# A change to a kernel

A Trainium2 kernel in Tile for eight cores. Each change is traced through the code before it is run; then its result is given, and at the end why.

## The inputs

From the reference program:

~~~python
D_MODEL = 1024
BATCH = 1
SEQ = 512
DEPTH = 1
GRID_W = 64
CTX_LEN = 256
N_HEADS = 8
N_KV_HEADS = 2
HEAD_DIM = 128
ATTN_DIM = N_HEADS * HEAD_DIM
KV_DIM = N_KV_HEADS * HEAD_DIM
Q_BLOCK = 128
ROPE_THETA = 10000.0
ROPE_AXIS_DIM = HEAD_DIM // 2
SSM_DIM = 512
SSM_GROUP = 16
N_SSM_GROUPS = SSM_DIM // SSM_GROUP
SSM_STATE = 64
N_DIRECTIONS = 2
DT_MIN = 1e-3
DT_MAX = 1e-1
N_BRANCHES = 2
Q_END = ATTN_DIM
K_END = Q_END + KV_DIM
V_END = K_END + KV_DIM
U_END = V_END + SSM_DIM
D_IN = U_END + N_BRANCHES * D_MODEL
D_FF = 2816
CONV_W = 3
N_MOD = 6
EPS = 1e-6
kernel_name = 'hybrid_s5_gqa_convffn_dit_prefix'
~~~

## The kernel

This version passes the check below. Parts that the changes do not touch are left out, as marked.

~~~python
import math
import ml_dtypes
import numpy as np
import concourse.bass as bass
import concourse.tile as tile
from concourse import mybir
from concourse.kernels.custom_comms.mesh import (
    tile_mesh_alltoall_device,
    tile_mesh_einops_device,
)
BF = mybir.dt.bfloat16
F32 = mybir.dt.float32
HF = mybir.dt.float16
ALU = mybir.AluOpType
ACT = mybir.ActivationFunctionType
AX = mybir.AxisListType.X
GROUPS = [list(range(8))]
EIGHT = ("core_a", "core_b", "hbm")
EPS = 1e-6
QS = math.sqrt(128.0)
RND = 12582912.0
def input_shard_spec():
# ... lines 23 to 39 left out
def _rope_tables():
    inv = 10000.0 ** (-np.arange(0, 64, 2, dtype=np.float64) / 64.0)
    t = np.arange(512)
    ang = np.concatenate([(t // 64)[:, None] * inv, (t % 64)[:, None] * inv], axis=-1)
    cos, sin = np.cos(ang), np.sin(ang)
    c = np.repeat(cos, 2, axis=1)
    s = np.stack([-sin, sin], axis=-1).reshape(512, 128)
    both = np.stack([c, s], axis=1)
    return both.reshape(4, 128, 2, 128).transpose(1, 0, 2, 3).astype(np.float16)
def _ssm_index_table():
    k = np.zeros((128, 114), np.float32)
    i9, i8 = np.arange(9), np.arange(8)
    k[:64, 0:9] = i9
    k[64:, 0:9] = 8 - i9
    k[:64, 9:17] = 7 - i8
    k[64:, 9:17] = i8
    k[:, 17] = 1.0
    k[:, 18:114] = 8.0 * np.arange(96)
    return k
class InOrder:
    def __init__(self, tc, engine):
        self.tc, self.engine = tc, engine
    def __getattr__(self, name):
        call = getattr(self.engine, name)
        def issue(*args, **kwargs):
            return self.tc.keep_in_program_order(call(*args, **kwargs))
        return issue
def kernel(tc, ins, outs):
    nc = tc.nc
    V, S, G, T = nc.vector, nc.scalar, nc.gpsimd, nc.tensor
    sp = nc.sync
    Vo, So, Go, To, spo = (InOrder(tc, e) for e in (V, S, G, T, sp))
# ... lines 72 to 79 left out
    ):
        def wt(name, shape, dt=BF, tag=None):
            return W.tile(shape, dt, name=name, tag=tag or name)
        def bank(dt=F32, tag="b", bufs=2):
            return PS.tile([128, 512 if dt == F32 else 1024], dt, name=tag, tag=tag, bufs=bufs)
        def sbank(dt=F32):
            return bank(dt, "s", 2)
        def gather(dst, src, pat="R p f -> S p R f", stream=None):
            tile_mesh_einops_device(tc, dst, src, repeat=pat, replica_groups=GROUPS, stream=stream)
        warm = wt("warm", [128, 2], F32)
# ... lines 90 to 96 left out
        ident = cst[:, 114:178].bitcast(BF)
        idh = wt("idh", [128, 128], HF)
        lam = wt("lam", [128, 2, 4])
        rope = wt("rope", [128, 4, 2, 128], HF)
# ... lines 101 to 109 left out
        S.dma_start(out=cc[:, 0:1], in_=ins["c"][:, :].rearrange("o p -> p o"))
        S.dma_start(out=cc[:, 1:2], in_=ins["c_ctx"][:].unsqueeze(1))
# ... lines 112 to 133 left out
        idf = wt("idf", [128, 128], F32)
        onesf = wt("onesf", [128, 128], F32)
# ... lines 136 to 146 left out
        E = [wt(f"E{i}", [128, 4, 17, 16]) for i in range(2)]
# ... lines 148 to 163 left out
        Vo.tensor_scalar(out=th2[:], in0=th2[:], scalar1=0.5, scalar2=0.5, op0=ALU.mult, op1=ALU.add)
        Vo.tensor_tensor(out=sc2[:], in0=th2[:], in1=cc[:], op=ALU.mult)
# ... lines 166 to 174 left out
        wg = wt("wg", [128, 8, 256])
# ... lines 176 to 178 left out
        xo = wt("xo", [128, 4, 128])
        wo = wt("wo", [128, 8, 128])
        wup = wt("wup", [128, 8, 2, 352])
# ... lines 182 to 199 left out
        cwr = wt("cwr", [8, 352])
# ... lines 201 to 203 left out
        fw = wt("fw", [128, 1])
# ... lines 205 to 215 left out
        def rsqrt(dst, src, n, eng=G):
            eng.tensor_scalar(out=dst, in0=src, scalar1=n * EPS, scalar2=None, op0=ALU.add)
            nh = neghalf[:, 0:src.shape[1]] if len(src.shape) == 2 else neghalf[:, 0:src.shape[1] * src.shape[2]].rearrange("p (a b) -> p a b", a=src.shape[1])
            eng.tensor_tensor(out=dst, in0=dst, in1=nh, op=ALU.pow)
# ... lines 220 to 222 left out
        def square(j):
            sq = TMP.tile([128, 1024], BF, name="sq", tag="pb" if j in (1, 4) else "pn")
            xj = xin[j // 2][:, j % 2, :]
            if j in (1, 4):
                Vo.scalar_tensor_tensor(out=sq[:], in0=xj, scalar=1.0, in1=xj, op0=ALU.mult, op1=ALU.mult, accum_out=ss1[:, j:j + 1])
            else:
                So.activation(sq[:], xj, ACT.Square, accum_out=ss1[:, j:j + 1])
        def scale_x(j):
            Vo.tensor_scalar(out=xn[j // 2][:, j % 2, :], in0=xin[j // 2][:, j % 2, :], scalar1=r1[:, j:j + 1], scalar2=32.0, op0=ALU.mult, op1=ALU.mult)
# ... lines 232 to 244 left out
        Vo.tensor_tensor(out=den[:], in0=lam[:, 0, :], in1=lam[:, 0, :], op=ALU.mult)
        Vo.tensor_tensor(out=t4[:], in0=lam[:, 1, :], in1=lam[:, 1, :], op=ALU.mult)
        Vo.tensor_tensor(out=f1[:], in0=lam[:, 1, :], in1=dts[:], op=ALU.mult)
        Vo.tensor_tensor(out=lr[:], in0=lam[:, 0, :], in1=dts[:], op=ALU.mult)
        Vo.tensor_scalar(out=f1[:], in0=f1[:], scalar1=1.0 / (2 * math.pi), scalar2=None, op0=ALU.mult)
        Vo.tensor_tensor(out=den[:], in0=den[:], in1=t4[:], op=ALU.add)
        Vo.tensor_scalar(out=rnd[:, :, 0], in0=f1[:], scalar1=RND, scalar2=RND, op0=ALU.add, op1=ALU.subtract)
        Vo.tensor_tensor(out=kl[:, :, 0:18], in0=kvb[:, :, 0:18], in1=lr[:].unsqueeze(2).broadcast_to([128, 4, 18]), op=ALU.mult)
        Vo.tensor_scalar(out=kl[:, :, 18], in0=lr[:], scalar1=8.0, scalar2=None, op0=ALU.mult)
        Vo.tensor_tensor(out=f1[:], in0=f1[:], in1=rnd[:, :, 0], op=ALU.subtract)
        Vo.reciprocal(out=den[:], in_=den[:])
        Vo.tensor_tensor(out=ang[:], in0=kvb, in1=f1[:].unsqueeze(2).broadcast_to([128, 4, 114]), op=ALU.mult)
        square(2)
        square(3)
        rsqrt(r1[:, 2:4], ss1[:, 2:4], 1024, Go)
        So.activation(mg[:], kl[:], ACT.Exp)
        So.activation(D0[:, :, 1:96], mg[:, :, 18:19].broadcast_to([128, 4, 95]), ACT.Copy)
        angf = ang[:].rearrange("p a b -> p (a b)")
        Vo.tensor_scalar(out=rnd[:].rearrange("p a b -> p (a b)"), in0=angf, scalar1=RND, scalar2=RND, op0=ALU.add, op1=ALU.subtract)
# ... lines 264 to 268 left out
        Vo.tensor_tensor(out=ang[:], in0=ang[:], in1=rnd[:], op=ALU.subtract)
        sn = wt("sn", [128, 4, 114], F32)
        cm1 = wt("cm1", [128, 4, 114], F32)
        cs = wt("cs", [128, 4, 114], F32)
        So.activation(sn[:], ang[:], ACT.Sin, scale=6.2831850)
        So.activation(cm1[:], ang[:], ACT.Sin, scale=3.1415925)
        scale_x(2)
        scale_x(3)
        tv = sbank(BF)
        To.transpose(tv[:, 0:64], vecs[:], ident[0:64, 0:64])
        vt = wt("vt", [128, 64], F32)
        Vo.tensor_copy(vt[:], tv[:, 0:64])
        tl2 = sbank(BF)
        for i in range(2):
            To.transpose(tl2[:, 64 + 64 * i:128 + 64 * i], Cn[i][:].rearrange("p d n -> p (d n)"), ident[0:64, 0:64])
        CT = wt("CT", [128, 4, 4, 16], F32)
        So.activation(CT[:, 0:2].rearrange("p a b c -> p (a b c)"), tl2[:, 64:192], ACT.Copy)
        So.activation(CT[:, 2:4].rearrange("p a b c -> p (a b c)"), tl2[:, 64:192], ACT.Copy, scale=-1.0)
        Vo.tensor_reduce(out=red1[:].rearrange("p a b -> p (a b)"), in_=mr1[:].rearrange("p r f -> p f r"), axis=AX, op=ALU.add)
        Vo.tensor_tensor(out=red1[:], in0=red1[:], in1=vt[:, 0:16].unsqueeze(2).broadcast_to([128, 16, 2]), op=ALU.add)
        Vo.scalar_tensor_tensor(out=A1[:], in0=red1[:, 8:16, :], scalar=1.0, in1=vt[:, 48:56].unsqueeze(2).broadcast_to([128, 8, 2]), op0=ALU.add, op1=ALU.mult)
        tpc = PS.tile([128, 2048], HF, name="tpc", tag="sc", bufs=2)
        for k in range(8):
            tp = bank(HF) if k % 4 < 2 else sbank(HF)
            for j in range(4):
                To.transpose(tp[:, j * 128:(j + 1) * 128], xn[j // 2][:, j % 2, k * 128:(k + 1) * 128], idh[:])
# ... lines 295 to 301 left out
        for k in range(8):
            So.activation(hT[:, k, 512:768], tpc[:, k * 256:(k + 1) * 256], ACT.Identity, bias=red1[:, k, 1:2], scale=A1[:, k, 1:2])
        qkT = wt("qkT", [128, 4, 2, 2, 128], HF)
        def rope_table(i):
            qv = qkw[:, i].rearrange("p (a b) -> p a b", b=2)[:, :, ::-1]
            Go.tensor_tensor(out=qkT[:, :, 0, i, :], in0=rope[:, :, 0, :], in1=qkw[:, i].unsqueeze(1).broadcast_to([128, 4, 128]), op=ALU.mult)
            Go.tensor_tensor(out=qkT[:, :, 1, i, :].rearrange("p j (a b) -> p j a b", b=2), in0=rope[:, :, 1, :].rearrange("p j (a b) -> p j a b", b=2),
                             in1=qv.unsqueeze(1).broadcast_to([128, 4, 64, 2]), op=ALU.mult)
        rope_table(1)
        Pre = wt("Pre", [128, 4, 18], F32)
        Pim = wt("Pim", [128, 4, 18], F32)
        Vo.scalar_tensor_tensor(out=cm1[:], in0=cm1[:], scalar=-2.0, in1=cm1[:], op0=ALU.mult, op1=ALU.mult)
        Vo.tensor_tensor(out=Pim[:], in0=mg[:, :, 0:18], in1=sn[:, :, 0:18], op=ALU.mult)
        Vo.tensor_scalar(out=cs[:], in0=cm1[:], scalar1=1.0, scalar2=None, op0=ALU.add)
        Vo.tensor_tensor(out=Pre[:], in0=mg[:, :, 0:18], in1=cs[:, :, 0:18], op=ALU.mult)
        nr = wt("nr", [128, 4], F32)
# ... lines 318 to 322 left out
        Vo.tensor_tensor(out=nr[:], in0=mg[:, :, 17], in1=cm1[:, :, 17], op=ALU.mult)
        Vo.tensor_scalar(out=t4c[:], in0=mg[:, :, 17], scalar1=-1.0, scalar2=None, op0=ALU.add)
        Vo.tensor_tensor(out=nr[:], in0=nr[:], in1=t4c[:], op=ALU.add)
        Vo.tensor_tensor(out=t4b[:], in0=ni, in1=lam[:, 1, :], op=ALU.mult)
        Vo.tensor_tensor(out=fim[:], in0=ni, in1=lam[:, 0, :], op=ALU.mult)
        Vo.tensor_tensor(out=fre[:], in0=nr[:], in1=lam[:, 0, :], op=ALU.mult)
        Vo.tensor_tensor(out=t4c[:], in0=nr[:], in1=lam[:, 1, :], op=ALU.mult)
        Vo.tensor_tensor(out=fre[:], in0=fre[:], in1=t4b[:], op=ALU.add)
        Vo.tensor_tensor(out=fim[:], in0=fim[:], in1=t4c[:], op=ALU.subtract)
        Vo.tensor_tensor(out=fre[:], in0=fre[:], in1=den[:], op=ALU.mult)
        Vo.tensor_tensor(out=fim[:], in0=fim[:], in1=den[:], op=ALU.mult)
        def cmul(eng, ore, oim, ar, ai, br, bi, shape, ta, tb):
            eng.tensor_tensor(out=ta, in0=ar, in1=br, op=ALU.mult)
            eng.tensor_tensor(out=tb, in0=ai, in1=bi, op=ALU.mult)
            eng.tensor_tensor(out=ore, in0=ta, in1=tb, op=ALU.subtract)
            eng.tensor_tensor(out=ta, in0=ar, in1=bi, op=ALU.mult)
            eng.tensor_tensor(out=tb, in0=ai, in1=br, op=ALU.mult)
            eng.tensor_tensor(out=oim, in0=ta, in1=tb, op=ALU.add)
        Bb = wt("Bb", [128, 2, 4, 16], F32)
        sh = [128, 4, 16]
        tbb = wt("tbb", [128, 2, 4, 16], F32, tag="tbb")
        cmul(Vo, Bb[:, 0], Bb[:, 1], fre[:].unsqueeze(2).broadcast_to(sh), fim[:].unsqueeze(2).broadcast_to(sh), Bn[0][:], Bn[1][:], sh, tbb[:, 0], tbb[:, 1])
        rope_table(0)
        tcx = wt("tcx", [128, 2, 4, 9, 16], F32, tag="wmodA")
        sh9 = [128, 4, 9, 16]
        cxr, cxi = (t[:, :, 0:9].unsqueeze(3).broadcast_to(sh9) for t in (Pre, Pim))
        ctr, cti, ctrn, ctin = (CT[:, i].unsqueeze(2).broadcast_to(sh9) for i in range(4))
        lo, hi = slice(0, 64), slice(64, 128)
        def half_steps(i, op):
            return ((E[i][lo, :, 8:17, :], tcx[lo, 0], tcx[lo, 1], op), (E[i][hi, :, 0:9, :], tcx[hi, 0], tcx[hi, 1], op))
# ... lines 353 to 356 left out
        def cx_step(n=1):
            for _ in range(n):
                o, a, b, op = next(cx_steps)
                Go.tensor_tensor(out=o, in0=a, in1=b, op=op)
        def gate(i, pg):
            for k in range(8):
                To.matmul(pg, wg[:, k, i * 128:(i + 1) * 128], hT[:, k, 0:512], start=(k == 0), stop=(k == 7))
            So.activation(tg[:, i, :], pg, ACT.Tanh, scale=0.5)
        def qkv(j):
            pq = pqs[j]
            h0 = 0 if j < 4 else 1
            for k in range(8):
                To.matmul(pq[:, 128 * h0:384], hT[:, k, j * 128:(j + 1) * 128], wqkv[:, k, 128 * h0:384], start=(k == 0), stop=(k == 7))
        def sums(j):
            for h in range(0 if j < 4 else 1, 2):
                sq2 = TMP.tile([128, 128], BF, name="sq2")
                So.activation(sq2[:], pqs[j][:, h * 128:(h + 1) * 128], ACT.Square, accum_out=ssq[:, j, h:h + 1])
        def norm_factors(j0):
            h0 = 0 if j0 < 4 else 1
            rsqrt(rqk[:, j0:j0 + 2, h0:2], ssq[:, j0:j0 + 2, h0:2], 128, Go)
        def values(j):
            So.activation(vsb[:, j, :], pqs[j][:, 256:384], ACT.Copy)
        def scale_qk(j):
            for h in range(2):
                So.activation(qkn[:, j, h], pqs[j][:, h * 128:(h + 1) * 128], ACT.Copy, scale=rqk[:, j, h:h + 1])
        def rope_norm(j):
            if j < 4:
                rt = TMP.tile([128, 2, 128], HF, name="rt", tag="rt")
                rt2 = TMP.tile([128, 2, 128], HF, name="rt2", tag="rt2")
                Vo.tensor_tensor(out=rt[:], in0=qkn[:, j], in1=qkT[:, j, 0], op=ALU.mult)
                Vo.tensor_tensor(out=rt2[:].rearrange("p h (a b) -> p h a b", b=2), in0=qkn[:, j].rearrange("p h (a b) -> p h a b", b=2)[:, :, :, ::-1],
                                 in1=qkT[:, j, 1].rearrange("p h (a b) -> p h a b", b=2), op=ALU.mult)
                Vo.tensor_tensor(out=qkb[:, j], in0=rt[:], in1=rt2[:], op=ALU.add)
            else:
                Vo.scalar_tensor_tensor(out=qkb[:, j, 1], in0=pqs[j][:, 128:256], scalar=rqk[:, j, 1:2], in1=qkw[:, 1, :], op0=ALU.mult, op1=ALU.mult)
        def qk_transposes(j0, tq):
            for i in range(2):
                if j0 < 4:
                    To.transpose(tq[:, 256 + i * 128:384 + i * 128], qkb[:, j0 + i, 0, :], idh[:])
                To.transpose(tq[:, i * 128:(i + 1) * 128], qkb[:, j0 + i, 1, :], idh[:])
            So.activation(kT[:, j0 * 128:j0 * 128 + 256], tq[:, 0:256], ACT.Copy)
            if j0 < 4:
                Vo.tensor_copy(qT[:, j0 * 128:j0 * 128 + 256], tq[:, 256:512])
# ... lines 400 to 407 left out
        sct = [PS.tile([128, 1024], F32, name="pq", tag="sc", bufs=2) for _ in range(2)]
# ... lines 409 to 418 left out
        So.activation(warm[:], warm[:], ACT.Exp)
        up = sbank()
        for s in range(8):
            for k in range(8):
                To.matmul(up[:, s * 64:(s + 1) * 64], hTf[:, k * 768 + s:k * 768 + s + 1017:8], wu[:, k, :], start=(k == 0), stop=(k == 7))
        scale_qk(0)
        uc = wt("uc", [128, 4, 8, 16])
        So.activation(uc[:].rearrange("p g s q -> p s g q"), up[:].rearrange("p (s g q) -> p s g q", s=8, g=4), ACT.Copy)
        TE = [wt(f"TE{i}", [128, 4, 8, 16]) for i in range(2)]
        sh = [128, 4, 8, 16]
        ta = wt("ta", sh, F32)
        tb = wt("tb", sh, F32)
        cmul(Vo, TE[0][:], TE[1][:],
             Pre[:, :, 9:17].unsqueeze(3).broadcast_to(sh), Pim[:, :, 9:17].unsqueeze(3).broadcast_to(sh),
             Bb[:, 0].unsqueeze(2).broadcast_to(sh), Bb[:, 1].unsqueeze(2).broadcast_to(sh), sh, ta[:], tb[:])
        wp = sbank(BF)
        for i in range(2):
            for g in range(4):
                To.transpose(wp[:, (i * 4 + g) * 128:(i * 4 + g + 1) * 128], TE[i][:, g].rearrange("p s q -> p (s q)"), ident)
        wpv = wp[:].rearrange("p (i g d n) -> p i g d n", i=2, g=4, d=2)
        for i in range(2):
            So.activation(W1z[:, i, :, 0, 0:64], wpv[:, i, :, 0, :], ACT.Copy)
            So.activation(W1z[:, i, :, 1, 64:128], wpv[:, i, :, 1, :], ACT.Copy)
        rope_norm(0)
        tu = sbank(BF)
        for g in range(4):
            To.transpose(tu[:, g * 96:(g + 1) * 96], uc[0:96, g].rearrange("p s q -> p (s q)"), ident[0:96, 0:96])
        tuv = tu[:, 0:384].rearrange("p (g c) -> p g c", g=4)
        Uf = wt("Uf", [128, 448])
# ... lines 448 to 452 left out
        Vo.tensor_copy(Ufv[:, :, 32:96], tuv[:, :, 0:64])
        Vo.tensor_copy(Urv[:, :, 0:32], tuv[:, :, 64:96][:, :, ::-1])
        Vo.tensor_copy(Urv[:, :, 32:96], tuv[:, :, 0:64][:, :, ::-1])
        pqs[3] = bank()[:]
        qkv(3)
        scale_qk(1)
        rope_norm(1)
        sums(3)
        cx_step(3)
        norm_factors(2)
        cx_step(1)
        X = [sbank() for _ in range(2)]
        for i in range(2):
            for g in range(4):
                To.matmul(X[i][:, g * 96:(g + 1) * 96], W1z[:, i, g, 0, :], Uf[:, g * 96:(g + 1) * 96], start=True, stop=False)
                To.matmul(X[i][:, g * 96:(g + 1) * 96], W1z[:, i, g, 1, :], Ur[:, g * 96:(g + 1) * 96], start=False, stop=True)
        for j in range(4):
            values(j)
        for i in range(2):
            for e in range(2):
                So.activation(BdE[i][:, :, e, e::2, :], Bb[:, i].unsqueeze(2).broadcast_to([128, 4, 4, 16]), ACT.Copy)
        qkv(4)
        qkv(5)
        scale_qk(2)
        scale_qk(3)
        sums(4)
        sums(5)
        norm_factors(4)
        values(4)
        values(5)
        cT, sT = cs[:, :, 18:114], sn[:, :, 18:114]
        Xv = [X[i][:, 0:384].rearrange("p (g c) -> p g c", g=4) for i in range(2)]
        Z = [wt(f"Z{i}", [128, 4, 96], F32) for i in range(4)]
        R = [wt(f"R{i}", [128, 4, 96], F32) for i in range(2)]
        Vo.tensor_tensor(out=Z[0][:], in0=Xv[0], in1=cT, op=ALU.mult)
        Vo.tensor_tensor(out=Z[1][:], in0=Xv[1], in1=sT, op=ALU.mult)
        Vo.tensor_tensor(out=Z[2][:], in0=Xv[1], in1=cT, op=ALU.mult)
        Vo.tensor_tensor(out=Z[3][:], in0=Xv[0], in1=sT, op=ALU.mult)
        Vo.tensor_tensor(out=Z[0][:], in0=Z[0][:], in1=Z[1][:], op=ALU.add)
        Vo.tensor_tensor(out=Z[2][:], in0=Z[2][:], in1=Z[3][:], op=ALU.subtract)
        fl = lambda ap: ap.rearrange("p a b -> p (a b)")
        Vo.tensor_tensor_scan(out=fl(R[0][:]), data0=fl(D0[:]), data1=fl(Z[0][:]), initial=0.0, op0=ALU.mult, op1=ALU.add)
        Vo.tensor_tensor_scan(out=fl(R[1][:]), data0=fl(D0[:]), data1=fl(Z[2][:]), initial=0.0, op0=ALU.mult, op1=ALU.add)
        M0 = wt("M0", [128, 4, 8, 16])
        for g2_ in range(2):
            m0p = sbank()
            for gg in range(2):
                g = g2_ * 2 + gg
                o = m0p[:, gg * 256 + 16:gg * 256 + 240]
                for e in range(2):
                    for i in range(2):
                        To.matmul(o, BdE[i][:, g, e].rearrange("p s q -> p (s q)"),
                                 E[i][:, g, 2 - e:16 - e, :].rearrange("p j q -> p (j q)"),
                                 start=(e == 0 and i == 0), stop=(e == 1 and i == 1))
            mv = m0p[:].rearrange("p (g x q) -> p g x q", g=2, q=16)
            for a in range(4):
                rows = slice(32 * a, 32 * a + 32)
                So.activation(M0[rows, g2_ * 2:g2_ * 2 + 2], mv[rows, :, 7 - 2 * a:15 - 2 * a, :], ACT.Copy)
        Er = [wt(f"Er{i}", [128, 4, 8, 16]) for i in range(2)]
        for i in range(2):
            Go.tensor_copy(Er[i][lo], E[i][lo, :, 9:17])
            Go.tensor_copy(Er[i][hi], E[i][hi, :, 0:8])
        ud = wt("ud", [64, 4, 8, 16], F32)
        Go.tensor_tensor(out=ud[:], in0=uc[0:64], in1=dbc[:].rearrange("p (g q) -> p g q", g=4).unsqueeze(2).broadcast_to([64, 4, 8, 16]), op=ALU.mult)
        pgt = PS.tile([128, 1024], F32, name="pgt", tag="sc", bufs=2)
        gate(0, pgt[:, 0:512])
        mp2 = sbank()
        for t in range(32):
            To.matmul(mp2[:, t:t + 1], wmodBs[t // 16][:, 128 * (t % 16):128 * (t % 16) + 128], sc2[:, 0:1], start=True, stop=True)
        Y = [wt(f"Y{i}", [128, 4, 64], F32, tag=f"Z{i}") for i in range(4)]
        w = slice(31, 95)
        Vo.tensor_tensor(out=Y[0][:], in0=R[0][:, :, w], in1=cT[:, :, w], op=ALU.mult)
        Vo.tensor_tensor(out=Y[1][:], in0=R[1][:, :, w], in1=sT[:, :, w], op=ALU.mult)
        Vo.tensor_tensor(out=Y[2][:], in0=R[0][:, :, w], in1=sT[:, :, w], op=ALU.mult)
        Vo.tensor_tensor(out=Y[3][:], in0=R[1][:, :, w], in1=cT[:, :, w], op=ALU.mult)
        for i in range(2):
            op = ALU.subtract if i == 0 else ALU.add
            (Vo if i == 0 else Go).tensor_tensor(out=Ss[i][0:64, :, 0:64], in0=Y[2 * i][0:64], in1=Y[2 * i + 1][0:64], op=op)
            (Vo if i == 0 else Go).tensor_tensor(out=Ss[i][64:128, :, 0:64][:, :, ::-1], in0=Y[2 * i][64:128], in1=Y[2 * i + 1][64:128], op=op)
        for j in range(2, 6):
            rope_norm(j)
# ... lines 534 to 537 left out
        for i, (m_, b_) in enumerate(((0, 16), (16, 32), (24, 40))):
            Vo.scalar_tensor_tensor(out=ms2[:, :, i], in0=vt[:, b_:b_ + 8], scalar=0.125, in1=mp2[:, m_:m_ + 8], op0=ALU.mult, op1=ALU.add)
        Vo.tensor_scalar(out=ms2[:, :, 3], in0=vt[:, 56:64], scalar1=0.125, scalar2=None, op0=ALU.mult)
        Vo.scalar_tensor_tensor(out=ms2[:, :, 4:12], in0=vt[:, 24:32].unsqueeze(1).broadcast_to([128, 8, 8]), scalar=0.125,
                               in1=mp2[:, 8:16].unsqueeze(1).broadcast_to([128, 8, 8]), op0=ALU.mult, op1=ALU.add)
        mr2 = wt("mr2", [128, 8, 12], F32)
        tile_mesh_einops_device(tc, mr2[:], ms2[:], rearrange="R p S f -> S p R f", replica_groups=GROUPS, stream="b")
        def keep_warm(dst, n):
            for _ in range(n):
                To.matmul(dst, onesh[:], kT[:, 0:dst.shape[1]], start=True, stop=True)
        oT = wt("oT", [128, 512])
        mx = wt("mx", [128, 4], F32)
# ... lines 550 to 553 left out
        def scores(j):
            qj = qT[:, j * 128:(j + 1) * 128]
            scs[j] = PS.tile([128, 1024], F32, name="sc", tag="sc", bufs=2)[:, 0:768]
            To.matmul(scs[j][:, 0:512], qj, kT[:, 0:512], start=True, stop=True)
            To.matmul(scs[j][:, 512:768], qj, kT[:, 512:768], start=True, stop=True)
        def row_max(j):
            Vo.tensor_reduce(out=mx[:, j:j + 1], in_=scs[j], axis=AX, op=ALU.max)
            Vo.tensor_scalar(out=mx[:, j:j + 1], in0=mx[:, j:j + 1], scalar1=-QS, scalar2=None, op0=ALU.mult)
        def exps(j):
            pbs[j] = TMP.tile([128, 768], HF, name="pb", tag="pb")
            So.activation(pbs[j][:], scs[j], ACT.Exp, bias=mx[:, j:j + 1], scale=QS, accum_out=sm[:, j:j + 1])
        def normalise(j):
            Vo.reciprocal(out=ri[:, j:j + 1], in_=sm[:, j:j + 1])
            pns[j] = TMP.tile([128, 768], HF, name="pn")
            Vo.tensor_scalar(out=pns[j][:], in0=pbs[j][:], scalar1=ri[:, j:j + 1], scalar2=None, op0=ALU.mult)
        def p_transposes(j):
            pts = bank(HF)
            for i in range(6):
                To.transpose(pts[:, i * 128:(i + 1) * 128], pns[j][:, i * 128:(i + 1) * 128], idh[:])
            pTs[j] = TMP.tile([128, 768], HF, name="pT", tag="pT")
            So.activation(pTs[j][:], pts[:, 0:768], ACT.Copy)
        def pv(j):
            pos[j] = sbank()
            for i in range(6):
                To.matmul(pos[j][:, 0:128], vsb[:, i, :], pTs[j][:, i * 128:(i + 1) * 128], start=(i == 0), stop=(i == 5))
        def outputs(j):
            Vo.tensor_copy(oT[:, j * 128:(j + 1) * 128], pos[j][:, 0:128])
            if j % 2 == 1:
                h = j // 2
                gather(aT[h][:], oT[:, 256 * h:256 * h + 256], stream=h)
        yp = sbank()
        for g in range(4):
            o = yp[:, g * 128:(g + 1) * 128]
            To.matmul(o, Uf[:, g * 96 + 32:g * 96 + 160] if g < 3 else Uf[:, 320:448], M0[:, g].rearrange("p s q -> p (s q)"), start=True, stop=False)
            for i in range(2):
                To.matmul(o, Ss[i][:, g, :], Er[i][:, g].rearrange("p s q -> p (s q)"), start=False, stop=(i == 1))
# ... lines 590 to 592 left out
        Vo.tensor_tensor(out=yb[:].rearrange("p s g q -> p g s q"), in0=yp[0:64, :].rearrange("p (g s q) -> p g s q", g=4, s=8), in1=ud[:], op=ALU.add)
        row_max(0)
        exps(0)
        ty = sbank(BF)
        for s in range(8):
            To.transpose(ty[0:64, s * 64:(s + 1) * 64], yb[:, s].rearrange("p g q -> p (g q)"), ident[0:64, 0:64])
        pg1 = sbank()
        def gate1(ks):
            for k in ks:
                To.matmul(pg1[:], wg[:, k, 128:256], hT[:, k, 0:512], start=(k == 0), stop=(k == 7))
        gate1((0, 1))
        yT = wt("yT", [64, 512])
        yr = wt("yr", [64, 512])
        Vo.tensor_copy(yr[:].rearrange("p (c s) -> p s c", s=8), ty[0:64, 0:512].rearrange("p (s c) -> p s c", s=8))
        gq = wt("gq", [64, 512], F32)
        So.activation(gq[:], yr[:], ACT.Square, scale=math.sqrt(0.044715))
        row_max(1)
        exps(1)
        Vo.scalar_tensor_tensor(out=gq[:], in0=gq[:], scalar=1.0, in1=yr[:], op0=ALU.add, op1=ALU.mult)
        normalise(0)
        So.activation(gq[:], gq[:], ACT.Tanh, scale=math.sqrt(2.0 / math.pi))
        scores(2)
        gate1((2, 3, 4))
# ... lines 616 to 619 left out
        Vo.scalar_tensor_tensor(out=yT[:], in0=gq[:], scalar=1.0, in1=yr[:], op0=ALU.add, op1=ALU.mult)
# ... lines 621 to 629 left out
        normalise(2)
        pv(0)
        outputs(0)
        p_transposes(2)
        pv(1)
        normalise(3)
        outputs(1)
        So.activation(tg[:, 1, :], pg1[:], ACT.Tanh, scale=0.5)
        p_transposes(3)
        pv(2)
        outputs(2)
        pv(3)
        outputs(3)
        own = wt("own", [128, 12], F32)
        Vo.tensor_reduce(out=own[:], in_=mr2[:].rearrange("p r f -> p f r"), axis=AX, op=ALU.add)
        hg1 = wt("hg1", [128, 2], F32)
        A2 = wt("A2", [128, 1], F32)
        Vo.tensor_scalar(out=hg1[:, 0:1], in0=own[:, 0:1], scalar1=0.5, scalar2=None, op0=ALU.mult)
        Vo.scalar_tensor_tensor(out=A2[:], in0=own[:, 1:2], scalar=1.0, in1=own[:, 3:4], op0=ALU.add, op1=ALU.mult)
        Vo.tensor_tensor(out=hg1[:, 1:2], in0=hg1[:, 0:1], in1=A2[:], op=ALU.mult)
        sh2 = wt("sh2", [128, 8])
        Vo.tensor_copy(sh2[:], own[:, 4:12])
        halves = [slice(0, 256), slice(256, 512)]
        pgl = [PS.tile([128, 1024], F32, name="pgl", tag="sc", bufs=2)[:, 0:512], bank()[:]]
        pats = [PS.tile([128, 1024], F32, name="pat", tag="sc", bufs=2), bank()]
        for i in (1, 0):
            for g in range(4):
                To.matmul(pgl[i], wgl[:, g, i * 128:(i + 1) * 128], yA[:, g, :], start=(g == 0), stop=(g == 3))
        tb = wt("tbg", [128, 512])
        So.activation(warm[:, 0:1], warm[:, 0:1], ACT.Silu)
        So.activation(tb[:], pgl[1], ACT.Tanh, scale=0.25)
        m1 = wt("m1", [128, 512])
        m1p = wt("m1p", [128, 512], tag="gq")
        m2 = wt("m2", [128, 512], F32, tag="rnd")
        mT = wt("mT", [128, 512])
        mA = [wt(f"mA{h}", [128, 8, 256], tag=f"wmodB{h}") for h in range(2)]
        def attn_branch(h):
            for r in range(8):
                To.matmul(pats[h][:, 0:256], wab[:, r, :], aT[h][:, r, :], start=(r == 0), stop=(r == 7))
        def merge(h):
            sl = halves[h]
            Vo.scalar_tensor_tensor(out=m2[:, sl], in0=tg[:, 0, sl], scalar=1.0, in1=pats[h][:, 0:256], op0=ALU.add, op1=ALU.mult)
            Vo.scalar_tensor_tensor(out=mT[:, sl], in0=m1[:, sl], scalar=0.25, in1=m2[:, sl], op0=ALU.mult, op1=ALU.add)
            gather(mA[h][:], mT[:, sl], stream=h)
        attn_branch(0)
        attn_branch(1)
        for h, sl in enumerate(halves):
            Vo.scalar_tensor_tensor(out=m1p[:, sl], in0=tg[:, 1, sl], scalar=1.0, in1=pgl[0][:, sl], op0=ALU.add, op1=ALU.mult)
            Vo.scalar_tensor_tensor(out=m1[:, sl], in0=tb[:, sl], scalar=1.0, in1=m1p[:, sl], op0=ALU.add, op1=ALU.mult)
            merge(h)
        tcw = sbank(BF)
        for i in range(3):
            n = 128 if i < 2 else 96
            To.transpose(tcw[0:n, 8 * i:8 * i + 8], cwr[:, i * 128:i * 128 + n], ident[0:8, 0:8])
        cw = wt("cw", [128, 3, 2, 4], F32)
        Vo.tensor_copy(cw[:, 0:2].rearrange("p a b c -> p (a b c)"), tcw[:, 0:16])
        Vo.tensor_copy(cw[0:96, 2].rearrange("p b c -> p (b c)"), tcw[0:96, 16:24])
        pbz = sbank()
        for t in range(6):
            h, i = divmod(t, 3)
            n = 128 if i < 2 else 96
            for k in range(8):
                To.matmul(pbz[0:n, i * 2 + h:i * 2 + h + 1], wup[:, k, h, i * 128:i * 128 + n], sh2[:, k:k + 1], start=(k == 0), stop=(k == 7))
        bz = wt("bz", [128, 3, 2], F32)
        nbz = wt("nbz", [128, 3, 2], F32)
        cbt = wt("cbt", [128, 3, 2], F32)
        cwf = wt("cwf", [128, 3, 2], F32)
        for n, sl in ((128, slice(0, 2)), (96, slice(2, 3))):
            pv = pbz[0:n, 0:6].rearrange("p (i h) -> p i h", h=2)[:, sl]
            Vo.tensor_copy(bz[0:n, sl], pv)
            Vo.tensor_scalar(out=nbz[0:n, sl], in0=bz[0:n, sl], scalar1=-1.0, scalar2=None, op0=ALU.mult)
            Vo.tensor_reduce(out=cwf[0:n, sl], in_=cw[0:n, sl, :, 0:3], axis=AX, op=ALU.add)
            Vo.tensor_tensor(out=cbt[0:n, sl], in0=cwf[0:n, sl], in1=bz[0:n, sl], op=ALU.mult)
            Vo.tensor_tensor(out=cbt[0:n, sl], in0=cbt[0:n, sl], in1=cw[0:n, sl, :, 3], op=ALU.add)
        tx = sbank(BF)
        for j in range(4):
            To.transpose(tx[:, j * 128:(j + 1) * 128], xo[:, j, :], ident)
        xoT = wt("xoT", [128, 2, 512])
        Vo.tensor_copy(xoT[:, 0], tx[:, 0:512])
        Vo.tensor_scalar(out=xoT[:, 1], in0=xoT[:, 0], scalar1=A2[:, 0:1], scalar2=None, op0=ALU.mult)
        dgf = wt("dgf", [128, 2, 128], F32, tag="rope")
        So.activation(dgf[:, 0], idf[:], ACT.Copy, scale=own[:, 2:3])
        Vo.tensor_scalar(out=dgf[:, 1], in0=idf[:], scalar1=fw[:, 0:1], scalar2=None, op0=ALU.mult)
        pgf = sbank()
        To.matmul(pgf[:, 0:256], onesf[:], dgf[:].rearrange("p a b -> p (a b)"), start=True, stop=True)
        rows = wt("rows", [128, 2, 128], F32)
        Vo.tensor_copy(rows[:].rearrange("p a b -> p (a b)"), pgf[:, 0:256])
        cd = wt("cd", [128, 6, 3, 128], tag="wg")
        for t in range(6):
            h, i = divmod(t, 3)
            n = 128 if i < 2 else 96
            for j in range(3):
                So.activation(cd[0:n, t, j, 0:n], ident[0:n, 0:n], ACT.Copy, scale=cw[0:n, i, h, j:j + 1])
        x1 = wt("x1", [128, 512], F32, tag="ang")
        xs = wt("xs", [128, 512], tag="wu")
        sqx = wt("sqx", [128, 512], tag="TE0")
        xA = [wt(f"xA{h}", [128, 8, 256], tag=f"xn{h}") for h in range(2)]
        pss = sbank()
        def w_out(h):
            sl = halves[h]
            pw = bank()
            for r in range(8):
                To.matmul(pw[:, 0:256], wo[:, r, :], mA[h][:, r, :], start=(r == 0), stop=(r == 7))
            Vo.scalar_tensor_tensor(out=xs[:, sl], in0=pw[:, 0:256], scalar=hg1[:, 1:2], in1=xoT[:, 1, sl], op0=ALU.mult, op1=ALU.add)
            gather(xA[h][:], xs[:, sl], stream=h)
            Vo.scalar_tensor_tensor(out=x1[:, sl], in0=pw[:, 0:256], scalar=hg1[:, 0:1], in1=xoT[:, 0, sl], op0=ALU.mult, op1=ALU.add)
            So.activation(sqx[:, sl], x1[:, sl], ACT.Square)
        def square_sums(h):
            for j in (2 * h, 2 * h + 1):
                To.matmul(pss[:, j:j + 1], sqx[:, j * 128:(j + 1) * 128], ones[:, 0:1], start=True, stop=True)
        rows_of = (128, 128, 96)
        units = [(i, h) for i in range(3) for h in (1, 0)]
        pzs = {}
        def up_half(u, hh):
            i, h = units[u]
            n = rows_of[i]
            if u not in pzs:
                pzs[u] = bank() if u % 2 == 0 else sbank()
            for k in range(8):
                To.matmul(pzs[u][0:n, halves[hh]], wup[:, k, h, i * 128:i * 128 + n], xA[hh][:, k, :], start=(k == 0), stop=(k == 7))
        def first_up():
            up_half(0, 0)
        w_out(0)
        w_out(1)
        first_up()
        square_sums(0)
        square_sums(1)
        def norm_scale(part, nm, stream):
            sA = wt(f"ssA{nm}", [128, 8, 4], F32)
            gather(sA[:], part, stream=stream)
            r_ = wt(f"rr{nm}", [128, 4], F32)
            V.tensor_reduce(out=r_[:], in_=sA[:].rearrange("p r f -> p f r"), axis=AX, op=ALU.add)
            V.tensor_scalar(out=r_[:], in0=r_[:], scalar1=1024 * EPS, scalar2=None, op0=ALU.add)
            G.tensor_tensor(out=r_[:], in0=r_[:], in1=neghalf[:, 0:4], op=ALU.pow)
            return r_
        ssp = wt("ssp", [128, 1, 4], F32)
        V.tensor_copy(ssp[:, 0], pss[:, 0:4])
        r2 = norm_scale(ssp[:, 0], "2", "b")
        dg = wt("dg", [128, 4, 128], HF, tag="cm1")
        for j in range(4):
            Vo.tensor_scalar(out=dg[:, j, :], in0=idh[:], scalar1=r2[:, j:j + 1], scalar2=32.0, op0=ALU.mult, op1=ALU.mult)
        Rb = wt("Rb", [128, 512], F32, tag="ta")
        actT = wt("actT", [128, 3, 512])
        actA = [wt("act0", [128, 8, 512], tag="hT"), wt("act1", [128, 8, 512], tag="qkT"), wt("act2", [128, 8, 512], tag="yA")]
        x1t = wt("x1t", [128, 4, 128], F32, tag="wqkv")
        pccs = {}
        def conv(u):
            i, h = units[u]
            n = rows_of[i]
            if h == 1:
                pccs[i] = PS.tile([128, 1024], F32, name="pcc", tag="sc", bufs=2)
            zb = TMP.tile([128, 514], BF, name=f"zb{h}")
            V.tensor_tensor(out=zb[0:n, 1:513], in0=pzs[u][0:n, :], in1=Rb[0:n, :], op=ALU.mult)
            V.tensor_copy(zb[0:n, 0:514:513], nbz[0:n, i, h:h + 1].broadcast_to([n, 2]))
            pc = pccs[i][:, 512 * h:512 * h + 512]
            for j in range(3):
                To.matmul(pc[0:n, :], cd[0:n, h * 3 + i, j, 0:n], zb[0:n, j:j + 512], start=(j == 0), stop=(j == 2))
        def activate(i):
            n = rows_of[i]
            pcc = pccs[i]
            sg = TMP.tile([128, 512], BF, name="sg", tag="pT")
            S.activation(sg[0:n, :], pcc[0:n, 512:1024], ACT.Silu, bias=cbt[0:n, i, 1:2], scale=1.0)
            for hh, sl in enumerate(halves):
                if i == 2 or hh == 0:
                    cols = sl if i == 2 else slice(0, 512)
                    V.scalar_tensor_tensor(out=actT[0:n, i, cols], in0=pcc[0:n, cols], scalar=cbt[0:n, i, 0:1], in1=sg[0:n, cols], op0=ALU.add, op1=ALU.mult)
                    gather(actA[i][0:n][:, :, cols], actT[0:n, i, cols], stream=i if i < 2 else "yb"[hh])
        for u in range(1, 3):
            up_half(u, 0)
        up_half(0, 1)
        pR = PS.tile([128, 1024], F32, name="pR", tag="sc", bufs=2)
        To.matmul(pR[:, 0:512], onesh[:], dg[:].rearrange("p a b -> p (a b)"), start=True, stop=True)
        So.activation(Rb[:], pR[:, 0:512], ACT.Copy)
        up_half(1, 1)
        up_half(2, 1)
        conv(0)
        conv(1)
        activate(0)
        up_half(3, 0)
        up_half(3, 1)
        pxt = PS.tile([128, 1024], F32, name="pxt", tag="sc", bufs=2)
        for j in range(4):
            To.transpose(pxt[:, j * 128:(j + 1) * 128], x1[:, j * 128:(j + 1) * 128], idf[:])
        S.activation(x1t[:].rearrange("p a b -> p (a b)"), pxt[:, 0:512], ACT.Copy)
        conv(2)
        up_half(4, 0)
        up_half(4, 1)
        conv(3)
        activate(1)
        up_half(5, 0)
        up_half(5, 1)
        conv(4)
        conv(5)
        activate(2)
        py0 = PS.tile([128, 1024], F32, name="py", tag="sc", bufs=2)
        pyj = [py0[:, 0:128], py0[:, 512:640], bank()[:, 0:128], sbank()[:, 0:128]]
        for i in range(3):
            n = rows_of[i]
            for j in range(4):
                for r in range(8):
                    To.matmul(pyj[j], actA[i][0:n, r, j * 128:(j + 1) * 128], wdn[0:n, i, r, :],
                             start=(i == 0 and r == 0), stop=(i == 2 and r == 7))
        xt = wt("xt", [128, 4, 128])
        x2 = wt("x2", [128, 4, 128], F32, tag="tb")
        fin = [wt(f"fin{h}", [128, 2, 8, 128], tag=f"wmodB{h}") for h in range(2)]
        fo = [wt("fo0", [128, 2, 1024], tag="wmodA"), wt("fo1", [128, 2, 1024], tag="wup")]
        ss3 = [wt(f"ss3{h}", [128, 2], F32) for h in range(2)]
        sA3 = [wt(f"sA3{h}", [128, 8, 2], F32) for h in range(2)]
        r3 = [wt(f"r3{h}", [128, 2], F32) for h in range(2)]
        for h in range(2):
            js = slice(2 * h, 2 * h + 2)
            if h == 0:
                pyv = py0[:].rearrange("p (a b) -> p a b", a=2)[:, :, 0:128]
                V.tensor_tensor(out=x2[:, js], in0=pyv, in1=rows[:, 0].unsqueeze(1).broadcast_to([128, 2, 128]), op=ALU.mult)
            else:
                for j in (2, 3):
                    V.tensor_tensor(out=x2[:, j], in0=pyj[j], in1=rows[:, 0], op=ALU.mult)
            V.tensor_tensor(out=x2[:, js], in0=x2[:, js], in1=x1t[:, js], op=ALU.add)
            for j in (2 * h, 2 * h + 1):
                sq4 = TMP.tile([128, 128], BF, name="sq2")
                S.activation(sq4[:], x2[:, j], ACT.Square, accum_out=ss3[h][:, j % 2:j % 2 + 1])
            V.tensor_tensor(out=xt[:, js], in0=x2[:, js], in1=rows[:, 1].unsqueeze(1).broadcast_to([128, 2, 128]), op=ALU.mult)
            with tc.collective(replica_groups=GROUPS, shared_outs=[sA3[h][:], fin[h][:]], sems=2, stream=f"f{h}") as cx:
                inc = cx.remote_dma_broadcast_einops(sA3[h][:], ss3[h][:], remote_sem=cx.sems[0], repeat="R p f -> S p R f")
# ... lines 854 to 857 left out
        for h in range(2):
            V.tensor_reduce(out=r3[h][:], in_=sA3[h][:].rearrange("p r f -> p f r"), axis=AX, op=ALU.add)
            V.tensor_scalar(out=r3[h][:], in0=r3[h][:], scalar1=1024 * EPS, scalar2=None, op0=ALU.add)
            G.tensor_tensor(out=r3[h][:], in0=r3[h][:], in1=neghalf[:, 0:2], op=ALU.pow)
            for j in range(2):
# ... lines 863 to 865 left out
~~~

## The check

Each version is built for the chip and then run in the instruction-level simulator with its race detector on. The run must end, and the outputs must be finite and agree with the reference within bounds. A version can fail by a data race, a semaphore race, a deadlock, NaN or inf, wrong values, a read of memory that it has not written, or a refusal by the build. The simulator fills memory that was never written with NaN and refuses most reads of bytes that still belong to an earlier tile. Tile gives a tile its slot at its first write; tiles of one tag take their slots in the order in which the code first writes them, while other ready work may be reordered; a deadlock over slots is found when the kernel is built.

## Change 1, to the kernel above

~~~diff
--- before.py
+++ after.py
@@ -480,6 +480,8 @@
         norm_factors(4)
         values(4)
         values(5)
+        fwf = wt("fwf", [128, 1], F32)
+        So.activation(fwf[:], fw[:], ACT.Copy)
         cT, sT = cs[:, :, 18:114], sn[:, :, 18:114]
         Xv = [X[i][:, 0:384].rearrange("p (g c) -> p g c", g=4) for i in range(2)]
         Z = [wt(f"Z{i}", [128, 4, 96], F32) for i in range(4)]
@@ -671,55 +673,33 @@
             Vo.scalar_tensor_tensor(out=m2[:, sl], in0=tg[:, 0, sl], scalar=1.0, in1=pats[h][:, 0:256], op0=ALU.add, op1=ALU.mult)
             Vo.scalar_tensor_tensor(out=mT[:, sl], in0=m1[:, sl], scalar=0.25, in1=m2[:, sl], op0=ALU.mult, op1=ALU.add)
             gather(mA[h][:], mT[:, sl], stream=h)
+        wscr = PS.tile([128, 1024], F32, name="wscr", tag="sc", bufs=2)
         attn_branch(0)
         attn_branch(1)
         for h, sl in enumerate(halves):
             Vo.scalar_tensor_tensor(out=m1p[:, sl], in0=tg[:, 1, sl], scalar=1.0, in1=pgl[0][:, sl], op0=ALU.add, op1=ALU.mult)
             Vo.scalar_tensor_tensor(out=m1[:, sl], in0=tb[:, sl], scalar=1.0, in1=m1p[:, sl], op0=ALU.add, op1=ALU.mult)
             merge(h)
-        tcw = sbank(BF)
-        for i in range(3):
-            n = 128 if i < 2 else 96
-            To.transpose(tcw[0:n, 8 * i:8 * i + 8], cwr[:, i * 128:i * 128 + n], ident[0:8, 0:8])
-        cw = wt("cw", [128, 3, 2, 4], F32)
-        Vo.tensor_copy(cw[:, 0:2].rearrange("p a b c -> p (a b c)"), tcw[:, 0:16])
-        Vo.tensor_copy(cw[0:96, 2].rearrange("p b c -> p (b c)"), tcw[0:96, 16:24])
-        pbz = sbank()
-        for t in range(6):
-            h, i = divmod(t, 3)
-            n = 128 if i < 2 else 96
-            for k in range(8):
-                To.matmul(pbz[0:n, i * 2 + h:i * 2 + h + 1], wup[:, k, h, i * 128:i * 128 + n], sh2[:, k:k + 1], start=(k == 0), stop=(k == 7))
-        bz = wt("bz", [128, 3, 2], F32)
-        nbz = wt("nbz", [128, 3, 2], F32)
-        cbt = wt("cbt", [128, 3, 2], F32)
-        cwf = wt("cwf", [128, 3, 2], F32)
-        for n, sl in ((128, slice(0, 2)), (96, slice(2, 3))):
-            pv = pbz[0:n, 0:6].rearrange("p (i h) -> p i h", h=2)[:, sl]
-            Vo.tensor_copy(bz[0:n, sl], pv)
-            Vo.tensor_scalar(out=nbz[0:n, sl], in0=bz[0:n, sl], scalar1=-1.0, scalar2=None, op0=ALU.mult)
-            Vo.tensor_reduce(out=cwf[0:n, sl], in_=cw[0:n, sl, :, 0:3], axis=AX, op=ALU.add)
-            Vo.tensor_tensor(out=cbt[0:n, sl], in0=cwf[0:n, sl], in1=bz[0:n, sl], op=ALU.mult)
-            Vo.tensor_tensor(out=cbt[0:n, sl], in0=cbt[0:n, sl], in1=cw[0:n, sl, :, 3], op=ALU.add)
+        dgf = wt("dgf", [128, 2, 128], F32, tag="rope")
+        So.activation(dgf[:, 0], idf[:], ACT.Copy, scale=own[:, 2:3])
+        So.activation(dgf[:, 1], idf[:], ACT.Copy, scale=fwf[:, 0:1])
         tx = sbank(BF)
         for j in range(4):
             To.transpose(tx[:, j * 128:(j + 1) * 128], xo[:, j, :], ident)
         xoT = wt("xoT", [128, 2, 512])
         Vo.tensor_copy(xoT[:, 0], tx[:, 0:512])
         Vo.tensor_scalar(out=xoT[:, 1], in0=xoT[:, 0], scalar1=A2[:, 0:1], scalar2=None, op0=ALU.mult)
-        dgf = wt("dgf", [128, 2, 128], F32, tag="rope")
-        So.activation(dgf[:, 0], idf[:], ACT.Copy, scale=own[:, 2:3])
-        Vo.tensor_scalar(out=dgf[:, 1], in0=idf[:], scalar1=fw[:, 0:1], scalar2=None, op0=ALU.mult)
-        pgf = sbank()
-        To.matmul(pgf[:, 0:256], onesf[:], dgf[:].rearrange("p a b -> p (a b)"), start=True, stop=True)
-        rows = wt("rows", [128, 2, 128], F32)
-        Vo.tensor_copy(rows[:].rearrange("p a b -> p (a b)"), pgf[:, 0:256])
-        cd = wt("cd", [128, 6, 3, 128], tag="wg")
+        pcst = PS.tile([128, 1024], F32, name="pcst", tag="sc", bufs=2)
+        tcw, pbz = pcst[:, 0:24], pcst[:, 32:38]
+        for i in range(3):
+            n = 128 if i < 2 else 96
+            To.matmul(tcw[0:n, 8 * i:8 * i + 8], cwr[:, i * 128:i * 128 + n], ident[0:8, 0:8], start=True, stop=True)
         for t in range(6):
             h, i = divmod(t, 3)
             n = 128 if i < 2 else 96
-            for j in range(3):
-                So.activation(cd[0:n, t, j, 0:n], ident[0:n, 0:n], ACT.Copy, scale=cw[0:n, i, h, j:j + 1])
+            for k in range(8):
+                To.matmul(pbz[0:n, i * 2 + h:i * 2 + h + 1], wup[:, k, h, i * 128:i * 128 + n], sh2[:, k:k + 1], start=(k == 0), stop=(k == 7))
+        keep_warm(wscr[:, 0:256], 2)
         x1 = wt("x1", [128, 512], F32, tag="ang")
         xs = wt("xs", [128, 512], tag="wu")
         sqx = wt("sqx", [128, 512], tag="TE0")
@@ -750,10 +730,35 @@
         def first_up():
             up_half(0, 0)
         w_out(0)
+        keep_warm(wscr[:, 0:256], 2)
         w_out(1)
+        square_sums(0)
+        pgf = sbank()
+        To.matmul(pgf[:, 0:256], onesf[:], dgf[:].rearrange("p a b -> p (a b)"), start=True, stop=True)
+        rows = wt("rows", [128, 2, 128], F32)
+        Vo.tensor_copy(rows[:].rearrange("p a b -> p (a b)"), pgf[:, 0:256])
         first_up()
-        square_sums(0)
         square_sums(1)
+        cw = wt("cw", [128, 3, 2, 4], F32)
+        Vo.tensor_copy(cw[:, 0:2].rearrange("p a b c -> p (a b c)"), tcw[:, 0:16])
+        Vo.tensor_copy(cw[0:96, 2].rearrange("p b c -> p (b c)"), tcw[0:96, 16:24])
+        bz = wt("bz", [128, 3, 2], F32)
+        nbz = wt("nbz", [128, 3, 2], F32)
+        cbt = wt("cbt", [128, 3, 2], F32)
+        cwf = wt("cwf", [128, 3, 2], F32)
+        for n, sl in ((128, slice(0, 2)), (96, slice(2, 3))):
+            pb = pbz[0:n, 0:6].rearrange("p (i h) -> p i h", h=2)[:, sl]
+            Vo.tensor_copy(bz[0:n, sl], pb)
+            Vo.tensor_scalar(out=nbz[0:n, sl], in0=bz[0:n, sl], scalar1=-1.0, scalar2=None, op0=ALU.mult)
+            Vo.tensor_reduce(out=cwf[0:n, sl], in_=cw[0:n, sl, :, 0:3], axis=AX, op=ALU.add)
+            Vo.tensor_tensor(out=cbt[0:n, sl], in0=cwf[0:n, sl], in1=bz[0:n, sl], op=ALU.mult)
+            Vo.tensor_tensor(out=cbt[0:n, sl], in0=cbt[0:n, sl], in1=cw[0:n, sl, :, 3], op=ALU.add)
+        cd = wt("cd", [128, 6, 3, 128], tag="wg")
+        for t in range(6):
+            h, i = divmod(t, 3)
+            n = 128 if i < 2 else 96
+            for j in range(3):
+                So.activation(cd[0:n, t, j, 0:n], ident[0:n, 0:n], ACT.Copy, scale=cw[0:n, i, h, j:j + 1])
         def norm_scale(part, nm, stream):
             sA = wt(f"ssA{nm}", [128, 8, 4], F32)
             gather(sA[:], part, stream=stream)
@@ -773,26 +778,37 @@
         actA = [wt("act0", [128, 8, 512], tag="hT"), wt("act1", [128, 8, 512], tag="qkT"), wt("act2", [128, 8, 512], tag="yA")]
         x1t = wt("x1t", [128, 4, 128], F32, tag="wqkv")
         pccs = {}
+        cvt = wt("cvt", [128, 2, 512], F32, tag="xin2")
+        zbs = {}
+        def scaled(u):
+            i, h = units[u]
+            n = rows_of[i]
+            zbs[u] = zb = TMP.tile([128, 514], BF, name=f"zb{h}")
+            V.tensor_tensor(out=zb[0:n, 1:513], in0=pzs[u][0:n, :], in1=Rb[0:n, :], op=ALU.mult)
+            V.tensor_copy(zb[0:n, 0:514:513], nbz[0:n, i, h:h + 1].broadcast_to([n, 2]))
         def conv(u):
             i, h = units[u]
             n = rows_of[i]
             if h == 1:
                 pccs[i] = PS.tile([128, 1024], F32, name="pcc", tag="sc", bufs=2)
-            zb = TMP.tile([128, 514], BF, name=f"zb{h}")
-            V.tensor_tensor(out=zb[0:n, 1:513], in0=pzs[u][0:n, :], in1=Rb[0:n, :], op=ALU.mult)
-            V.tensor_copy(zb[0:n, 0:514:513], nbz[0:n, i, h:h + 1].broadcast_to([n, 2]))
             pc = pccs[i][:, 512 * h:512 * h + 512]
             for j in range(3):
-                To.matmul(pc[0:n, :], cd[0:n, h * 3 + i, j, 0:n], zb[0:n, j:j + 512], start=(j == 0), stop=(j == 2))
+                To.matmul(pc[0:n, :], cd[0:n, h * 3 + i, j, 0:n], zbs[u][0:n, j:j + 512], start=(j == 0), stop=(j == 2))
+        def conv_vector(u):
+            i, h = units[u]
+            cv, zb = cvt[:, h], zbs[u]
+            V.tensor_scalar(out=cv, in0=zb[:, 1:513], scalar1=cw[:, i, h, 1:2], scalar2=None, op0=ALU.mult)
+            for j in (0, 2):
+                V.scalar_tensor_tensor(out=cv, in0=zb[:, j:j + 512], scalar=cw[:, i, h, j:j + 1], in1=cv, op0=ALU.mult, op1=ALU.add)
         def activate(i):
             n = rows_of[i]
-            pcc = pccs[i]
+            gate_, val = (cvt[:, 1], cvt[:, 0]) if i == 0 else (pccs[i][:, 512:1024], pccs[i][:, 0:512])
             sg = TMP.tile([128, 512], BF, name="sg", tag="pT")
-            S.activation(sg[0:n, :], pcc[0:n, 512:1024], ACT.Silu, bias=cbt[0:n, i, 1:2], scale=1.0)
+            S.activation(sg[0:n, :], gate_[0:n, :], ACT.Silu, bias=cbt[0:n, i, 1:2], scale=1.0)
             for hh, sl in enumerate(halves):
                 if i == 2 or hh == 0:
                     cols = sl if i == 2 else slice(0, 512)
-                    V.scalar_tensor_tensor(out=actT[0:n, i, cols], in0=pcc[0:n, cols], scalar=cbt[0:n, i, 0:1], in1=sg[0:n, cols], op0=ALU.add, op1=ALU.mult)
+                    V.scalar_tensor_tensor(out=actT[0:n, i, cols], in0=val[0:n, cols], scalar=cbt[0:n, i, 0:1], in1=sg[0:n, cols], op0=ALU.add, op1=ALU.mult)
                     gather(actA[i][0:n][:, :, cols], actT[0:n, i, cols], stream=i if i < 2 else "yb"[hh])
         for u in range(1, 3):
             up_half(u, 0)
@@ -802,23 +818,29 @@
         So.activation(Rb[:], pR[:, 0:512], ACT.Copy)
         up_half(1, 1)
         up_half(2, 1)
-        conv(0)
-        conv(1)
-        activate(0)
+        scaled(0)
+        scaled(1)
+        scaled(2)
         up_half(3, 0)
         up_half(3, 1)
+        conv_vector(0)
+        scaled(3)
+        up_half(4, 0)
+        conv(2)
+        up_half(4, 1)
+        conv_vector(1)
+        activate(0)
+        conv(3)
+        activate(1)
+        scaled(4)
+        up_half(5, 0)
+        up_half(5, 1)
+        scaled(5)
+        conv(4)
         pxt = PS.tile([128, 1024], F32, name="pxt", tag="sc", bufs=2)
         for j in range(4):
             To.transpose(pxt[:, j * 128:(j + 1) * 128], x1[:, j * 128:(j + 1) * 128], idf[:])
         S.activation(x1t[:].rearrange("p a b -> p (a b)"), pxt[:, 0:512], ACT.Copy)
-        conv(2)
-        up_half(4, 0)
-        up_half(4, 1)
-        conv(3)
-        activate(1)
-        up_half(5, 0)
-        up_half(5, 1)
-        conv(4)
         conv(5)
         activate(2)
         py0 = PS.tile([128, 1024], F32, name="py", tag="sc", bufs=2)
~~~

### Trace

1. The diff, in order.
- After `values(5)`: new tile `fwf` [128,1] F32, written by a ScalarE copy of `fw`.
- Before `attn_branch(0)`: `wscr`, PSUM tag "sc", 4 KiB per partition, two banks.
- The old `tcw`, `pbz`, `bz`…`cbt` block is removed here. `dgf` (tag "rope") moves up, and its second half is now made by ScalarE with scale `fwf`.
- After `tx`: `pcst` (tag "sc") holds `tcw` in columns 0:24 and `pbz` in columns 32:38. `tcw` is now made by matmul instead of transpose. `keep_warm(wscr[:, 0:256], 2)` follows.
- Around `w_out`: a second `keep_warm`, `square_sums(0)` earlier, `pgf`/`rows` later, then `cw`, `bz`, `cd` later.
- `cvt` [128,2,512] F32, tag "xin2". `conv` is split into `scaled`, `conv` and `conv_vector`; `activate(0)` reads `cvt`.
- The tail schedule is reordered, and `pxt` now sits between `conv(4)` and `conv(5)`.

2. `fwf`. `So.activation(fwf[:], fw[:], ACT.Copy)` reads `fw`, bf16 [128,1] from `fw = wt("fw", [128, 1])`. Is `fw` written before this point? Its load is on a left-out line; the tile is made long before, and the next left-out block directly follows that line. Nothing printed places the load late, and it cannot be settled further. As a scale, `fwf[:, 0:1]` is F32 with one value per partition, the same form as `own[:, 2:3]`. Its value equals the former VectorE scalar, so `dgf[:, 1]` is unchanged.

3. `dgf` takes "rope" earlier. The `rope` tile is last read in `rope_table(0)`, long before. `own` is reduced before the merge. Size is 2×128×4 = 1024 bytes against `rope`'s 4×2×128×2 = 2048. The slot is free and large enough.

4. `tcw` by matmul. Stationary is `cwr[:, i*128:i*128+n]`, 8 partitions by n; moving is `ident[0:8, 0:8]`. The Trainium skill (TensorE) gives `lhsT.T @ rhs`, hence [n,8] = `cwr` transposed. Both operands are bf16 and the output is fp32, which is legal. For i=2, n=96 writes columns 16:24 on 96 partitions, and the reader is `tcw[0:96, 16:24]`. Columns 0:16 are read on 128 partitions and i=0,1 write 128. Nothing unwritten is read.

5. `tcw` and `pbz` share one 2 KiB bank. Can a `start=True` damage a neighbour? The skill's PSUM page says `first_mm` clears the written-bits of the bank over the quadrants written, not the data. The tcw matmuls are single-shot groups. In `pbz`, t=0 runs k=0..7 into column 0 and finishes, t=1 does the same for column 2 (i=1,h=0), and the last, t=5, for column 5. `To` keeps that order, so no group is open when the next start comes. Finished columns keep their data. The bits never matter for a completed column.

6. Tag "sc", two slots, by first write: `pgl[0]`, `pats[0]`, `pcst`, `wscr`, `pR`, `pccs[1]`, `pccs[2]`, `pxt`, `py0`. `wscr` is requested before `pcst` but written after it; the slot follows the write.
- `pcst` needs `pats[0]` or `pgl[0]` back. Their last reads are m2 in `merge(0)` and m1p for h=1, both emitted earlier on VectorE and depending only on earlier PE work.
- `wscr` takes the other. Its last access is the `keep_warm` before `w_out(1)`.
- `pR` needs either back; `pcst` is last read by the `bz` copies, before `pR` in code.
- `pccs[1]` (conv(2)) and `pccs[2]` (conv(4)) need `pR` (ended by the Rb copy) and one older tile.
- `pxt` needs `pccs[1]`, last read in `activate(1)`, which stands before it and needs only conv(2), conv(3). `conv(5)` writes the already held `pccs[2]`.
- `py0` takes the slot of `pxt` or `pccs[2]`.
No cycle arises.

7. `wscr` is never read. Both `keep_warm` calls write 256 columns with start and stop, reading `onesh` and `kT[:, 0:256]`. `onesh` is used again for `pR`, so it is live. `kT` is written at columns 0:768 by `qk_transposes`, and no printed later tile names the tag "kT". The operands are valid.

8. Tag "s", two slots: `tx`, `pss`, `pgf`, `pzs[1]`, `pzs[3]`, `pzs[5]`. `pss` is now first written by `square_sums(0)` ahead of `pgf`. `pgf` needs `tx` back, ended by the copy into `xoT`, which is earlier. `pzs[1]` needs `pgf`, ended by the `rows` copy, which needs only the `pgf` matmul. `pzs[3]` needs `pss`, ended by the `ssp` copy after `square_sums(1)`, or `pzs[1]`, ended by `scaled(1)`. `pzs[5]` needs the other. Does `square_sums(0)` wait on something behind it? It reads `sqx` half 0, from `w_out(0)`'s Square, ahead on ScalarE. All edges point backward.

9. Tag "b": `pgl[1]`, `pats[1]`, two `pw`, `pzs[0]`, `pzs[2]`, `pzs[4]`. `up_half(4, 0)` needs `pzs[0]`, whose reader `scaled(0)` is emitted before it. `pzs[2]` follows the second `pw`, ended by x1's write. Satisfied.

10. `cw`, `bz`, `cd` are later. Who reads them first? `nbz` in `scaled(0)`, `cw` in `conv_vector(0)`, `cbt` in `activate(0)`, `cd` in `conv(2)`: all after. The tag "wg" is free since the last gate1. `pb` names a view here, not a function, and the helper dictionaries are named `pbs`.

11. `zb` buffers. Tags zb1 (u=0,2,4) and zb0 (u=1,3,5); TMP's count is left out. With two slots, `scaled(2)` fills the second zb1 while `zbs[0]` is live; `scaled(4)` needs `zbs[0]` back, and `conv_vector(0)` precedes it. `scaled(5)` needs `zbs[1]`, and `conv_vector(1)` precedes it. With one slot, would `scaled(2)` block `conv_vector(0)`? These use plain `V`, so `conv_vector(0)` is ready work that may go first; it needs `zbs[0]` and `cw` only. `scaled(3)` would likewise await `conv_vector(1)`, which needs `zbs[1]`. PE reaches `conv(2)` after `up_half(4, 0)`, which needs only `scaled(0)`. Either count leaves a schedule.

12. `conv_vector` values. u=0 gives i=0,h=1, so `cvt[:, 1]`; u=1 gives `cvt[:, 0]`. The first op is `zb[:, 1:513]` times tap 1; j=0 adds `zb[:, 0:512]`, j=2 adds `zb[:, 2:514]`. The former matmul used the same shift j with `cw[..., i, h, j]`. n=128 for i=0, so full partitions are written; `scaled` writes columns 1:513 and, by stride 513, columns 0 and 513. The in-place accumulate has identical input and output patterns, so the partial-overlap hazard does not apply. The scalar is F32 per partition.

13. `activate(0)`: the gate is `cvt[:, 1]` (h=1, formerly 512:1024), the value `cvt[:, 0]`. The conditional does not evaluate `pccs[0]`. Both halves are written before the call. The gather order across streams 0, 1, "y", "b" is unchanged.

14. `cvt` under "xin2": 2×512×4 = 4096 bytes. `xin[j // 2]` for j up to 5 implies three tiles of 2×1024 elements, 4096 bytes if 2-byte. Creation is left out. Their reads end in `square` and `scale_x`, early; no printed tile reuses that tag.

15. Weighing. Nothing traced fails. The riskiest new access is `scaled(2)` filling a zb1 buffer before `conv_vector(0)` has read the earlier one. It closes on `zbs[u] = zb = TMP.tile(...)`, a separate tile, with the reader on unordered `V`. Remaining doubt lies in left-out lines: the load of `fw` and the tag "xin2". The forecast is that the version passes.

Verdict before the run: it passes the check (chance of passing: 84 in 100).

### Result

The version passed the check.

## Why change 1 passed

A near version deadlocked:

~~~text
concourse.bass_interp.DeadlockException: Deadlock detected!
Tile s_1142 (needed by I-1181, InstMatmult from kernel.py::65) is waiting for a slot of tag 's' (without tag= or offset=, a tile's tag is its name) of pool 'ps' (bufs=2); all of that tag's slots are held by s_1082, s_1086.
If the tiles on a line above must be live at the same time, raise bufs= for their tag or give some of them another tag.
Core 0, ins I-1182, InstMatmult from kernel.py::65 deadlocked waiting for instruction I-1181, InstMatmult from kernel.py::65 to start in instruction I-1182
[cut]
~~~

From that version to this one (the hunks that bear on the fault; 3 others are left out):

~~~diff
--- before.py
+++ after.py
@@ -690,9 +690,9 @@
         Vo.tensor_copy(xoT[:, 0], tx[:, 0:512])
         Vo.tensor_scalar(out=xoT[:, 1], in0=xoT[:, 0], scalar1=A2[:, 0:1], scalar2=None, op0=ALU.mult)
-        tcw = sbank(BF)
+        pcst = PS.tile([128, 1024], F32, name="pcst", tag="sc", bufs=2)
+        tcw, pbz = pcst[:, 0:24], pcst[:, 32:38]
         for i in range(3):
             n = 128 if i < 2 else 96
-            To.transpose(tcw[0:n, 8 * i:8 * i + 8], cwr[:, i * 128:i * 128 + n], ident[0:8, 0:8])
-        pbz = sbank()
+            To.matmul(tcw[0:n, 8 * i:8 * i + 8], cwr[:, i * 128:i * 128 + n], ident[0:8, 0:8], start=True, stop=True)
         for t in range(6):
             h, i = divmod(t, 3)
@@ -739,4 +739,5 @@
         Vo.tensor_copy(rows[:].rearrange("p a b -> p (a b)"), pgf[:, 0:256])
         first_up()
+        square_sums(1)
         cw = wt("cw", [128, 3, 2, 4], F32)
         Vo.tensor_copy(cw[:, 0:2].rearrange("p a b c -> p (a b c)"), tcw[:, 0:16])
@@ -747,11 +748,10 @@
         cwf = wt("cwf", [128, 3, 2], F32)
         for n, sl in ((128, slice(0, 2)), (96, slice(2, 3))):
-            pv = pbz[0:n, 0:6].rearrange("p (i h) -> p i h", h=2)[:, sl]
-            Vo.tensor_copy(bz[0:n, sl], pv)
+            pb = pbz[0:n, 0:6].rearrange("p (i h) -> p i h", h=2)[:, sl]
+            Vo.tensor_copy(bz[0:n, sl], pb)
             Vo.tensor_scalar(out=nbz[0:n, sl], in0=bz[0:n, sl], scalar1=-1.0, scalar2=None, op0=ALU.mult)
             Vo.tensor_reduce(out=cwf[0:n, sl], in_=cw[0:n, sl, :, 0:3], axis=AX, op=ALU.add)
             Vo.tensor_tensor(out=cbt[0:n, sl], in0=cwf[0:n, sl], in1=bz[0:n, sl], op=ALU.mult)
             Vo.tensor_tensor(out=cbt[0:n, sl], in0=cbt[0:n, sl], in1=cw[0:n, sl, :, 3], op=ALU.add)
-        square_sums(1)
         cd = wt("cd", [128, 6, 3, 128], tag="wg")
         for t in range(6):
~~~

The weak place is tag "s", two slots, where `tx`, `pss` and `pgf` follow one another. Vector work through `Vo` and PE work through `To` keep program order. A "s" tile needed by PE therefore must not wait for a Vector read that sits behind a read of a later PE result.

In the near version `tcw = sbank(BF)` and `pbz = sbank()` also took "s" slots. Their last reads, the `cw` and `bz` copies, stand after the `rows` copy. That copy reads `pgf`, whose matmul stands after `square_sums(0)`, the first write of `pss`. So `pss` waits for a slot, the slot for those copies, the copies for `rows`, and `rows` for a matmul behind `pss`: a cycle. The message fits: I-1181, a matmul, waits for a slot of 's' held by s_1082 and s_1086, and I-1182 waits for I-1181. Likely s_1142 is `pss` and the holders are `tcw` and `pbz`; the message names no variables.

Here `pcst` carries both on tag "sc", so `pss` takes an older free slot and `pgf` takes the one that the `xoT` copy frees. On "sc", `pcst` delays nothing before the copies: `wscr` takes the other slot, and `pR` is written later. The deciding rule is the two-slot count from the message plus the orders in the code.

On a chip. No chip run of this version is shown, and a pass in the simulator leaves that open.

The trace in hindsight. The forecast was right. Step 8 decided it: "`pgf` needs `tx` back, ended by the copy into `xoT`", with step 6 placing `pcst` on "sc". Recounted, no step that the forecast rests on is false. Step 10 calls `conv_vector(0)` the first reader of `cw`, but `cwf`, `cbt` and `cd` read it earlier, inside the moved block and after its copies, so nothing changes. Step 15 ranked `scaled(2)` filling a second zb1 buffer as riskiest; the near run shows the nearer danger was the "s" slots. Steps 8 and 9 omit `pyj[3]` and `pyj[2]`, the last tiles of "s" and "b". Steps 2, 7, 11 and 14 rested on left-out lines: the `fw` load, the making of `kT` and `onesh`, the TMP count and `xin`. The pass shows that none of them fails in the simulator, but leaves the TMP count unknown. The one-slot branch in step 11 is a guess about reordering, and nothing printed shows whether it was run.

To carry over. When reads of a PSUM tile move behind later PE work kept in program order, list the first writes of its tag and check that no tile needing a slot precedes, on PE, a matmul that the releasing read waits for.
